# A change to a kernel

A Trainium2 kernel in Tile. Each change is traced through the code before it is run; then its result is given, and at the end why.

## The inputs

From the reference program:

~~~python
D_MODEL = 2048
BATCH = 1
SEQ = 256
DEPTH = 2
GRID_W = 64
CTX_LEN = 256
D_MIX = D_MODEL
SGU_WIDTH = D_MIX // 2
SGU_GROUPS = 8
SGU_GROUP_DIM = SGU_WIDTH // SGU_GROUPS
CHUNK = 128
ATTN_WIDTH = D_MIX - SGU_WIDTH
HEAD_DIM = 128
N_Q_HEADS = ATTN_WIDTH // HEAD_DIM
N_KV_HEADS = 2
KV_WIDTH = N_KV_HEADS * HEAD_DIM
Q_BLOCK = 128
ROPE_THETA = 10000.0
EPS = 1e-6
SPLIT_POINTS = (
    SGU_WIDTH,
    2 * SGU_WIDTH,
    3 * SGU_WIDTH,
    3 * SGU_WIDTH + ATTN_WIDTH,
    3 * SGU_WIDTH + ATTN_WIDTH + KV_WIDTH,
    3 * SGU_WIDTH + ATTN_WIDTH + 2 * KV_WIDTH,
)
KV_START = SPLIT_POINTS[3]
KV_END = SPLIT_POINTS[5]
D_IN = SPLIT_POINTS[5] + ATTN_WIDTH
kernel_name = "hybrid_sgu_gqa_prefix_dit_block"
_drawn_inputs = setup_inputs
def setup_inputs(seed: int = 0) -> dict:
    key = jax.random.key(seed)
    ks = jax.random.split(key, 16)
    f32 = jnp.float32
    nrm = lambda k, shape: jax.random.normal(k, shape, f32)
    return {
        "x": nrm(ks[0], (BATCH, SEQ, D_MODEL)),
        "c": nrm(ks[1], (BATCH, D_MODEL)),
        "ctx": nrm(ks[2], (BATCH, CTX_LEN, D_MODEL)),
        "c_ctx": nrm(ks[3], (D_MODEL,)),
        "norm_w": 1.0 + 0.02 * nrm(ks[4], (DEPTH, D_MODEL)),
        "w_mod": 0.5 * D_MODEL ** -0.5 * nrm(ks[5], (DEPTH, D_MODEL, 3 * D_MODEL)),
        "b_mod": 0.01 * nrm(ks[6], (DEPTH, 3 * D_MODEL)),
        "w_in": D_MODEL ** -0.5 * nrm(ks[7], (DEPTH, D_MODEL, D_IN)),
        "w_sgu": CHUNK ** -0.5 * nrm(ks[8], (DEPTH, SGU_GROUPS, CHUNK, CHUNK)),
        "b_sgu": 1.0 + 0.02 * nrm(ks[9], (DEPTH, SGU_GROUPS, CHUNK)),
        "v_norm_w": 1.0 + 0.02 * nrm(ks[10], (DEPTH, SGU_GROUPS, SGU_GROUP_DIM)),
        "q_norm_w": 1.0 + 0.02 * nrm(ks[11], (DEPTH, HEAD_DIM)),
        "k_norm_w": 1.0 + 0.02 * nrm(ks[12], (DEPTH, HEAD_DIM)),
        "w_out": D_MIX ** -0.5 * nrm(ks[13], (DEPTH, D_MIX, D_MODEL)),
    }
def setup_inputs(seed=0):
    import zlib
    import numpy as np
    out = dict(_drawn_inputs(seed))
    spreads = {}
    factors = {'ctx': 5.516,
     'norm_w': 8.0,
     'b_mod': 6.729,
     'b_sgu': 8.0,
     'v_norm_w': 8.0,
     'q_norm_w': 8.0,
     'k_norm_w': 8.0}
    for name, (base, spread) in spreads.items():
        noise = np.random.default_rng([zlib.crc32(name.encode()), seed]).standard_normal(out[name].shape)
        drawn = base * np.exp(spread * noise) if base else spread * noise
        out[name] = __import__('jax').numpy.asarray(drawn.astype(out[name].dtype))
    for name, factor in factors.items():
        out[name] = (out[name] * factor).astype(out[name].dtype)
    return out
~~~

## The kernel

This version passes the check below.

~~~python
from contextlib import ExitStack
import concourse.bass as bass
import concourse.tile as tile
from concourse import mybir
from concourse._compat import with_exitstack
F32 = mybir.dt.float32
F32R = mybir.dt.float32r
AF = mybir.ActivationFunctionType
ALU = mybir.AluOpType
AX = mybir.AxisListType
PSUM = bass.MemoryType.PSUM
P = 128
D = 2048
KT = D // P
SEQ = 256
CTX = 256
NTOK = SEQ + CTX
D_IN = 5632
EPS = 1e-6
HD = 128
NLAT = SEQ // P
NT = NTOK // P
LAT = (0, 1)
CTXT = (2, 3)
@with_exitstack
def mixer_kernel(ctx: ExitStack, tc: tile.TileContext, a, out):
    nc = tc.nc
    V, S, G, T = nc.vector, nc.scalar, nc.gpsimd, nc.tensor
    cp = ctx.enter_context(tc.tile_pool(name="const", bufs=1))
    u8 = ctx.enter_context(tc.tile_pool(name="u8", bufs=14))
    rawp = ctx.enter_context(tc.tile_pool(name="rawp", bufs=3))
    hlp = ctx.enter_context(tc.tile_pool(name="hlp", bufs=3))
    sp = ctx.enter_context(tc.tile_pool(name="small", bufs=2))
    accp = ctx.enter_context(tc.tile_pool(name="accp", bufs=4, space=PSUM))
    modp = ctx.enter_context(tc.tile_pool(name="modp", bufs=1, space=PSUM))
    msp = ctx.enter_context(tc.tile_pool(name="msp", bufs=3, space=PSUM))
    cnt = [0]
    def nm(s):
        cnt[0] += 1
        return f"{s}_{cnt[0]}"
    def big(shape, dt=F32, s="big"):
        return u8.tile(shape, dt, tag="u8", name=nm(s))
    def misc(s="ms"):
        return msp.tile([P, 512], F32, tag="ms", name=nm(s))
    def const(shape, s, dt=F32):
        return cp.tile(shape, dt, tag=s, name=nm(s))
    def small(shape, tag, dt=F32, bufs=None):
        kw = {} if bufs is None else {"bufs": bufs}
        return sp.tile(shape, dt, tag=tag, name=nm(tag), **kw)
    def t2(shape, s, dt=F32):
        return sp.tile(shape, dt, tag="t2", name=nm(s), bufs=13)
    def view(ap, pat, **kw):
        return ap.rearrange(pat, **kw)
    cc = const([P, KT, 2], "cc")
    nc.sync.dma_start(out=cc, in_=a["cc"])
    xt = []
    for tt in range(NT):
        t_ = big([P, D], s="x")
        src = a["x"] if tt < NLAT else a["ctx"]
        r0 = (tt % NLAT) * P
        nc.sync.dma_start(out=t_, in_=src[r0:r0 + P, :])
        xt.append(t_)
    ident = const([P, P], "ident")
    G.dma_start(out=ident, in_=a["ident"])
    sel = const([P, 2], "sel")
    G.dma_start(out=sel, in_=a["sel"])
    selg0 = const([P, 2, P], "selg0")
    G.dma_start(out=selg0, in_=a["selg"])
    selg = const([P, 2, P], "selg", F32R)
    V.tensor_copy(selg, selg0)
    nhalf = const([P, 16], "nhalf")
    V.memset(nhalf, -0.5)
    sc = const([P, KT, 32], "sc")
    V.memset(sc, 0.0)
    S.activation(sc[:, :, 0:2], cc, AF.Silu)
    def load_bc(dst, row):
        G.dma_start(out=dst, in_=row.partition_broadcast(P))
    def layer_consts(l):
        L = {}
        bm = const([P, 2 * KT], "bm")
        G.dma_start(out=bm, in_=a["bmt"][l])
        nw = const([P, KT], "nw")
        G.dma_start(out=nw, in_=a["nwt"][l])
        b1 = const([P, KT], "b1")
        V.tensor_scalar(out=b1, in0=bm[:, KT:], scalar1=1.0, scalar2=None, op0=ALU.add)
        L["bm"], L["nw"], L["b1"] = bm, nw, b1
        L["A"] = sp.tile([P, KT, 2], F32, tag="modA", name=nm("modA"))
        L["B"] = sp.tile([P, KT, 2], F32, tag="modB", name=nm("modB"))
        return L
    def layer_consts2(l, L):
        ws = const([P, 8, P], "ws")
        G.dma_start(out=ws, in_=a["wst"][l])
        bs = const([P, 8, P], "bs")
        load_bc(view(bs, "p g t -> p (g t)"), view(a["b_sgu"][l], "g t -> (g t)"))
        vn = const([P, 8], "vn")
        G.dma_start(out=vn, in_=a["vnt"][l])
        L["ws"], L["bs"], L["vn"] = ws, bs, vn
        cs = t2([P, 2, 2, HD], "cs")
        G.dma_start(out=cs, in_=a["cossin"])
        for key, wname, scl in (("k", "k_norm_w", None), ("q", "q_norm_w", HD ** -0.5)):
            w = const([P, HD], "w" + key)
            load_bc(w, a[wname][l])
            if scl is not None:
                V.tensor_scalar(out=w, in0=w, scalar1=scl, scalar2=None, op0=ALU.mult)
            C = const([P, NLAT, HD], "C" + key)
            Sn = const([P, NLAT, HD], "S" + key)
            wb = view(w, "p (o d) -> p o d", o=1).broadcast_to([P, NLAT, HD])
            V.tensor_tensor(out=C, in0=cs[:, 0], in1=wb, op=ALU.mult)
            ws4 = view(w, "p (x h d) -> p x h d", x=2, h=2)
            for h in range(2):
                for n in range(NLAT):
                    V.tensor_tensor(
                        out=view(Sn[:, n], "p (x h d) -> p x h d", x=2, h=2)[:, :, h],
                        in0=view(cs[:, 1, n], "p (x h d) -> p x h d", x=2, h=2)[:, :, h],
                        in1=ws4[:, :, 1 - h], op=ALU.mult)
            L["w" + key], L["C" + key], L["S" + key] = w, C, Sn
    def raw_piece(W, col0, g):
        r = rawp.tile([P, 4, 512], F32, tag="raw", name=nm("raw"))
        nc.sync.dma_start(
            out=r, in_=view(W[4 * g * P:(4 * g + 4) * P, col0:col0 + 512], "(k p) n -> p k n", p=P))
        return r
    def split_pieces(r):
        res = []
        for s in range(2):
            hi = hlp.tile([P, 2, 512], F32R, tag="hi", name=nm("hi"))
            lo = hlp.tile([P, 2, 512], F32R, tag="lo", name=nm("lo"))
            rs = r[:, 2 * s:2 * s + 2, :]
            S.copy(hi, rs)
            V.tensor_tensor(out=lo, in0=rs, in1=hi.bitcast(F32), op=ALU.subtract)
            res.append((hi, lo))
        return res
    def mod_items(l, col0, finish):
        st = {}
        for g in range(4):
            def one(g=g):
                if g == 0:
                    st["ps"] = modp.tile([P, 512], F32, tag="mod", name=nm("mod"))
                r = raw_piece(a["w_mod"][l], col0, g)
                with tc.high_priority(offset=400):
                    for j in range(4):
                        T.matmul(st["ps"][32 * j:32 * j + 32, :], sc[:, 4 * g + j, :], r[:, j, :],
                                 start=(g == 0), stop=(g == 3))
                    if g == 3:
                        finish(st["ps"])
            yield one
    def finish_ab(L, kind, c):
        def f(ps):
            part = t2([P, 512], "part")
            V.tensor_copy(part, ps)
            p2 = misc("ab")
            for j in range(4):
                T.matmul(p2[:, 2 * j:2 * j + 2], part[:, j * P:(j + 1) * P], sel, start=True, stop=True)
            p2v = view(p2[:, 0:8], "p (j c) -> p j c", c=2)
            k4 = slice(4 * c, 4 * c + 4)
            def bc(t_):
                return view(t_[:, k4], "p (j o) -> p j o", o=1).broadcast_to([P, 4, 2])
            if kind == "shift":
                V.tensor_tensor(out=L["B"][:, k4, :], in0=p2v, in1=bc(L["bm"]), op=ALU.add)
            else:
                V.tensor_tensor(out=L["A"][:, k4, :], in0=p2v, in1=bc(L["b1"]), op=ALU.add)
                V.tensor_tensor(out=L["A"][:, k4, :], in0=L["A"][:, k4, :], in1=bc(L["nw"]), op=ALU.mult)
        return f
    def finish_gate(l, c, streams, dst):
        def f(ps):
            hi = t2([P, 512], "parth", F32R)
            lo = t2([P, 512], "partl", F32R)
            S.copy(hi, ps)
            V.tensor_tensor(out=lo, in0=ps, in1=hi.bitcast(F32), op=ALU.subtract)
            gb = t2([P, 512], "gb")
            load_bc(gb, a["b_mod"][l, 2 * D + 512 * c:2 * D + 512 * c + 512])
            for s in streams:
                pg = misc("pg")
                T.matmul(pg, selg[:, s, :], hi, start=True, stop=False)
                T.matmul(pg, selg[:, s, :], lo, start=False, stop=True)
                V.tensor_tensor(out=dst[s], in0=pg, in1=gb, op=ALU.add)
        return f
    def ab_items(l, L, c):
        yield from mod_items(l, 512 * c, finish_ab(L, "shift", c))
        yield from mod_items(l, D + 512 * c, finish_ab(L, "scale", c))
    bgq = []
    def bg(n):
        for _ in range(n):
            if bgq:
                bgq.pop(0)()
    def three(ps, lh, rh, first, last):
        (lhi, llo), (rhi, rlo) = lh, rh
        T.matmul(ps, lhi, rhi, start=first, stop=False)
        T.matmul(ps, lhi, rlo, start=False, stop=False)
        T.matmul(ps, llo, rhi, start=False, stop=last)
    def gemm_tok(W, col0, lhs, tts, evac, order=(0, 1, 2, 3), pace=1):
        ps = {tt: accp.tile([P, 512], F32, tag="acc", name=nm("acc")) for tt in tts}
        for gi, g in enumerate(order):
            pcs = split_pieces(raw_piece(W, col0, g))
            for s in range(2):
                for tt in tts:
                    for k in range(2):
                        kt = 4 * g + 2 * s + k
                        three(ps[tt], lhs(kt, tt), (pcs[s][0][:, k, :], pcs[s][1][:, k, :]),
                              gi == 0 and s == 0 and k == 0, gi == 3 and s == 1 and k == 1)
            bg(pace)
        for tt in tts:
            evac(tt, ps[tt])
    def gemm_feat(W, col0, rhs, ntok, evac, pace=1):
        ps = [accp.tile([P, 512], F32, tag="acc", name=nm("acc")) for _ in range(4)]
        for g in range(4):
            pcs = split_pieces(raw_piece(W, col0, g))
            for s in range(2):
                for fb in range(4):
                    fs = slice(fb * P, (fb + 1) * P)
                    for k in range(2):
                        kt = 4 * g + 2 * s + k
                        three(ps[fb][:, :ntok], (pcs[s][0][:, k, fs], pcs[s][1][:, k, fs]), rhs(kt),
                              g == 0 and s == 0 and k == 0, g == 3 and s == 1 and k == 1)
            bg(pace)
        for fb in range(4):
            evac(fb, ps[fb][:, :ntok])
    def rstd_of(ss, n, mean_n):
        r = small([P, 16], "rs", bufs=6)[:, :n]
        V.tensor_scalar(out=r, in0=ss, scalar1=1.0 / mean_n, scalar2=EPS, op0=ALU.mult, op1=ALU.add)
        G.tensor_tensor(out=r, in0=r, in1=nhalf[:, :n], op=ALU.pow)
        return r
    def bc_last(ap, n, w):
        return view(ap, "p (h o) -> p h o", o=1).broadcast_to([P, n, w])
    def head_norm(q, n):
        sq = t2([P, 512], "sq")[:, :n * HD]
        S.activation(view(sq, "p (h d) -> p h d", h=n), q, AF.Square)
        ss = small([P, 16], "ss", bufs=6)[:, :n]
        V.tensor_reduce(out=ss, in_=view(sq, "p (h d) -> p h d", h=n), axis=AX.X, op=ALU.add)
        r = rstd_of(ss, n, HD)
        V.tensor_tensor(out=q, in0=q, in1=bc_last(r, n, HD), op=ALU.mult)
    def norm_rope(L, key, q, n, tt):
        head_norm(q, n)
        if tt >= NLAT:
            wb = view(L["w" + key], "p (o d) -> p o d", o=1).broadcast_to([P, n, HD])
            V.tensor_tensor(out=q, in0=q, in1=wb, op=ALU.mult)
            return
        C = view(L["C" + key][:, tt], "p (o d) -> p o d", o=1).broadcast_to([P, n, HD])
        tm = t2([P, 512], "sq")[:, :n * HD]
        t2v = view(tm, "p (h x e d) -> p h x e d", h=n, x=2, e=2)
        qv = view(q, "p h (x e d) -> p h x e d", x=2, e=2)
        Sv = view(L["S" + key][:, tt], "p (o x e d) -> p o x e d", o=1, x=2, e=2)
        for e in range(2):
            V.tensor_tensor(out=t2v[:, :, :, e], in0=qv[:, :, :, 1 - e],
                            in1=Sv[:, :, :, e].broadcast_to([P, n, 2, 32]), op=ALU.mult)
        V.tensor_tensor(out=q, in0=q, in1=C, op=ALU.mult)
        V.tensor_tensor(out=q, in0=q, in1=view(tm, "p (h d) -> p h d", h=n), op=ALU.add)
    def evac_split(hi, lo, ps):
        S.copy(hi, ps)
        V.tensor_tensor(out=lo, in0=ps, in1=hi.bitcast(F32), op=ALU.subtract)
    def prep_kv(L, kv):
        vs = big([P, 2, NT, 256], F32R, s="vs")
        for tt in range(NT):
            S.copy(vs[:, 0, tt], kv[:, tt, 256:])
            V.tensor_tensor(out=vs[:, 1, tt], in0=kv[:, tt, 256:], in1=vs[:, 0, tt].bitcast(F32),
                            op=ALU.subtract)
        kT = big([P, 2, 2, NTOK], F32R, s="kT")
        for tt in range(NT):
            k = view(kv[:, tt, 0:256], "p (h d) -> p h d", h=2)
            norm_rope(L, "k", k, 2, tt)
            ps = misc("kt")
            for h in range(2):
                T.transpose(out=ps[:, h * P:(h + 1) * P], in_=k[:, h, :], identity=ident)
            pv = view(ps[:, :256], "p (h d) -> p h d", h=2)
            ts = slice(tt * P, (tt + 1) * P)
            evac_split(kT[:, 0, :, ts], kT[:, 1, :, ts], pv)
        return kT, vs
    def attention(L, qa, kT, vs, hf, tt):
        q = qa[:, tt]
        norm_rope(L, "q", q, 4, tt)
        ps = misc("qt")
        for h in range(4):
            T.transpose(out=ps[:, h * P:(h + 1) * P], in_=q[:, h, :], identity=ident)
        qT = [t2([P, 4, P], f"qT{i}", F32R) for i in range(2)]
        evac_split(qT[0], qT[1], view(ps, "p (h d) -> p h d", h=4))
        k0 = 0 if tt < NLAT else SEQ
        nk = NTOK - k0
        nkt = nk // P
        for pair in range(2):
            pt = big([P, 2, 4, 2, P], F32R, s="pt")
            for i in range(2):
                h = 2 * pair + i
                s_ = misc("s")[:, :nk]
                three(s_, (qT[0][:, h], qT[1][:, h]), (kT[:, 0, hf, k0:], kT[:, 1, hf, k0:]), True, True)
                nmx = small([P, 1], "nmx", bufs=4)
                V.tensor_reduce(out=nmx, in_=s_, axis=AX.X, op=ALU.max, negate=True)
                p_ = t2([P, 512], "p")[:, :nk]
                sm = small([P, 1], "sm", bufs=4)
                S.activation(p_, s_, AF.Exp, bias=nmx, accum_out=sm)
                V.reciprocal(sm, sm)
                V.tensor_scalar(out=p_, in0=p_, scalar1=sm, scalar2=None, op0=ALU.mult)
                tp = misc("tp")
                for c in range(nkt):
                    T.transpose(out=tp[:, c * P:(c + 1) * P], in_=p_[:, c * P:(c + 1) * P], identity=ident)
                evac_split(pt[:, 0, :nkt, i, :], pt[:, 1, :nkt, i, :],
                           view(tp[:, :nk], "p (c q) -> p c q", c=nkt))
            o = misc("o")
            for c in range(nkt):
                kt_ = k0 // P + c
                vc = slice(hf * HD, (hf + 1) * HD)
                three(o[:, :256], (vs[:, 0, kt_, vc], vs[:, 1, kt_, vc]),
                      (view(pt[:, 0, c], "p h q -> p (h q)"), view(pt[:, 1, c], "p h q -> p (h q)")),
                      c == 0, c == nkt - 1)
            S.copy(qa[:, tt, 2 * pair:2 * pair + 2, :], view(o[:, :256], "p (h q) -> p h q", h=2))
    def gate_evac(func, buf, ntok):
        def f(fb, ps):
            t_ = t2([P, 512], "act")[:, :ntok]
            S.activation(t_, ps, func)
            b = buf[:, :, fb, :]
            V.tensor_tensor(out=b, in0=b, in1=view(t_, "p (n q) -> p n q", q=P), op=ALU.mult)
        return f
    def to_mix(buf, ntok):
        hi = big([P, 4, ntok], F32R, s="mh")
        lo = big([P, 4, ntok], F32R, s="ml")
        for fb in range(4):
            b = buf[:, :, fb, :]
            h_ = view(hi[:, fb], "p (n q) -> p n q", q=P)
            S.copy(h_, b)
            V.tensor_tensor(out=view(lo[:, fb], "p (n q) -> p n q", q=P), in0=b, in1=h_.bitcast(F32),
                            op=ALU.subtract)
        return hi, lo
    def sgu_v(L, buf, hf, nt):
        def f(tt, ps):
            b = buf[:, tt]
            S.activation(b, view(ps, "p (g d) -> p g d", g=4), AF.Gelu_apprx_tanh)
            head_norm(b, 4)
        return f
    def sgu_mix(L, buf, hf, nt):
        for g in range(4):
            gg = 4 * hf + g
            ps = misc("sg")[:, :nt * P]
            for tt in range(nt):
                T.matmul(ps[:, tt * P:(tt + 1) * P], buf[:, tt, g, :], L["ws"][:, gg, :], start=True, stop=True)
            V.scalar_tensor_tensor(
                out=buf[:, :, g, :], in0=view(ps, "p (n q) -> p n q", q=P), scalar=L["vn"][:, gg:gg + 1],
                in1=view(L["bs"][:, gg, :], "p (o q) -> p o q", o=1).broadcast_to([P, nt, P]),
                op0=ALU.mult, op1=ALU.add)
    U0, VS0, ZA0, Q0, KV0, ZB0 = 0, 1024, 2048, 3072, 4096, 4608
    L0 = layer_consts(0)
    mods0 = [list(ab_items(0, L0, c)) for c in range(4)]
    for it in mods0[0]:
        it()
    layer_consts2(0, L0)
    def row_rstd(t_, tag):
        ss = small([P, 16], "ss", bufs=6)
        for i in range(4):
            j_ = t2([P, 512], "sq")
            S.activation(j_, t_[:, 512 * i:512 * i + 512], AF.Square, accum_out=ss[:, i:i + 1])
        s1 = small([P, 16], "ss", bufs=6)[:, :1]
        V.tensor_reduce(out=s1, in_=ss[:, 0:4], axis=AX.X, op=ALU.add)
        return rstd_of(s1, 1, D)
    for tt in range(NT):
        r = row_rstd(xt[tt], tt)
        V.tensor_scalar(out=xt[tt], in0=xt[tt], scalar1=r, scalar2=None, op0=ALU.mult)
    xT = [big([P, 4, NTOK], s="xT") for _ in range(4)]
    for g in range(4):
        for tt in range(NT):
            ps = misc("xp")
            for j in range(4):
                k0 = (4 * g + j) * P
                T.transpose(out=ps[:, j * P:(j + 1) * P], in_=xt[tt][:, k0:k0 + P], identity=ident)
            eng = S.copy if tt % 2 else V.tensor_copy
            eng(xT[g][:, :, tt * P:(tt + 1) * P], view(ps, "p (j q) -> p j q", j=4))
    H = []
    kv0 = big([P, NT, 512], s="kv")
    qa0 = [big([P, NT, 4, P], s="qa") for _ in range(2)]
    dst0 = [(KV0, kv0)] + [(Q0 + 512 * i, view(qa0[i], "p n h d -> p n (h d)")) for i in range(2)]
    for g in range(4):
        hi = big([P, 4, NTOK], F32R, s="hh")
        lo = big([P, 4, NTOK], F32R, s="hl")
        for k in range(4):
            for s in range(2):
                xs = xT[g][:, k, s * SEQ:(s + 1) * SEQ]
                V.tensor_scalar(out=xs, in0=xs, scalar1=L0["A"][:, 4 * g + k, s:s + 1],
                                scalar2=L0["B"][:, 4 * g + k, s:s + 1], op0=ALU.mult, op1=ALU.add)
            S.copy(hi[:, k], xT[g][:, k])
            V.tensor_tensor(out=lo[:, k], in0=xT[g][:, k], in1=hi[:, k].bitcast(F32), op=ALU.subtract)
        H.append((hi, lo))
        nxt = list(mods0[g + 1]) if g < 3 else []
        for ci, (c0, dst) in enumerate(dst0):
            pcs = split_pieces(raw_piece(a["w_in"][0], c0, g))
            for it in nxt[3 * ci:3 * ci + 3]:
                it()
            for tt in range(NT):
                ps = accp.tile([P, 512], F32, tag="acc", name=nm("acc"))
                ts = slice(tt * P, (tt + 1) * P)
                for kk in range(4):
                    pc = pcs[kk // 2]
                    three(ps, (hi[:, kk, ts], lo[:, kk, ts]), (pc[0][:, kk % 2, :], pc[1][:, kk % 2, :]),
                          kk == 0, kk == 3)
                if g == 0:
                    V.tensor_copy(dst[:, tt], ps)
                else:
                    V.tensor_tensor(out=dst[:, tt], in0=ps, in1=dst[:, tt], op=ALU.add)
    kT, vs = prep_kv(L0, kv0)
    for hf in range(2):
        for tt in range(NT):
            attention(L0, qa0[hf], kT, vs, hf, tt)
    def rhs0(kt):
        return H[kt // 4][0][:, kt % 4, :], H[kt // 4][1][:, kt % 4, :]
    def lhs0(kt, tt):
        ts = slice(tt * P, (tt + 1) * P)
        return H[kt // 4][0][:, kt % 4, ts], H[kt // 4][1][:, kt % 4, ts]
    L1 = layer_consts(1)
    gates0 = {}
    def gate_items(l, c, streams, store):
        if l == 0:
            dst = {s: t2([P, 512], f"gate{s}") for s in streams}
        else:
            dst = {0: gl1[:, c]}
        store[c] = dst
        return list(mod_items(l, 2 * D + 512 * c, finish_gate(l, c, streams, dst)))
    ab1 = [list(mod_items(1, 512 * c + off, finish_ab(L1, kind, c)))
           for c in range(4) for kind, off in (("shift", 0), ("scale", D))]
    for i in range(7):
        bgq += ab1[i]
    w0 = a["w_in"][0]
    S2 = [None, None]
    MIX = {}
    S2[0] = big([P, NT, 4, P], s="s2")
    gemm_tok(w0, VS0, lhs0, range(NT), sgu_v(L0, S2[0], 0, NT))
    sgu_mix(L0, S2[0], 0, NT)
    gemm_feat(w0, U0, rhs0, NTOK, gate_evac(AF.Gelu_apprx_tanh, S2[0], NTOK))
    gemm_feat(w0, ZA0, rhs0, NTOK, gate_evac(AF.Silu, S2[0], NTOK))
    gemm_feat(w0, ZB0, rhs0, NTOK, gate_evac(AF.Silu, qa0[0], NTOK))
    MIX[2] = to_mix(qa0[0], NTOK)
    gemm_feat(w0, ZB0 + 512, rhs0, NTOK, gate_evac(AF.Silu, qa0[1], NTOK))
    MIX[3] = to_mix(qa0[1], NTOK)
    S2[1] = big([P, NT, 4, P], s="s2")
    gemm_tok(w0, VS0 + 512, lhs0, range(NT), sgu_v(L0, S2[1], 1, NT))
    sgu_mix(L0, S2[1], 1, NT)
    bgq += gate_items(0, 0, (0, 1), gates0)
    MIX[0] = to_mix(S2[0], NTOK)
    gemm_feat(w0, U0 + 512, rhs0, NTOK, gate_evac(AF.Gelu_apprx_tanh, S2[1], NTOK))
    gemm_feat(w0, ZA0 + 512, rhs0, NTOK, gate_evac(AF.Silu, S2[1], NTOK))
    MIX[1] = to_mix(S2[1], NTOK)
    x1 = []
    for tt in range(NT):
        t_ = big([P, D], s="x1")
        src = a["x"] if tt < NLAT else a["ctx"]
        r0 = (tt % NLAT) * P
        nc.sync.dma_start(out=t_, in_=src[r0:r0 + P, :])
        x1.append(t_)
    ss1 = [small([P, 4], f"ss1{tt}", bufs=1) for tt in range(NT)]
    def mixl0(kt, tt):
        ts = slice(tt * P, (tt + 1) * P)
        return MIX[kt // 4][0][:, kt % 4, ts], MIX[kt // 4][1][:, kt % 4, ts]
    for cn in range(4):
        if cn == 0:
            bgq += gate_items(0, 1, (0, 1), gates0) + ab1[7]
        elif cn < 3:
            bgq += gate_items(0, cn + 1, (0, 1), gates0)
        def ev(tt, ps, cn=cn):
            g_ = gates0[cn][0 if tt < NLAT else 1]
            t_ = t2([P, 512], "act")
            V.tensor_tensor(out=t_, in0=ps, in1=g_, op=ALU.mult)
            xs = x1[tt][:, 512 * cn:512 * cn + 512]
            V.tensor_tensor(out=xs, in0=xs, in1=t_, op=ALU.add)
            j_ = t2([P, 512], "sq")
            S.activation(j_, xs, AF.Square, accum_out=ss1[tt][:, cn:cn + 1])
        gemm_tok(a["w_out"][0], 512 * cn, mixl0, range(NT), ev, order=(2, 3, 0, 1), pace=2)
    def make_h(L, tts, stream):
        hs = [big([P, 8, 256], F32R, s="h1") for _ in range(4)]
        rs = []
        for tt in tts:
            s1 = small([P, 16], "ss", bufs=6)[:, :1]
            V.tensor_reduce(out=s1, in_=ss1[tt], axis=AX.X, op=ALU.add)
            rs.append(rstd_of(s1, 1, D))
        for g in range(4):
            xh = []
            for i, tt in enumerate(tts):
                x_ = t2([P, 512], f"xh{i}")
                V.tensor_scalar(out=x_, in0=x1[tt][:, 512 * g:512 * g + 512], scalar1=rs[i], scalar2=None,
                                op0=ALU.mult)
                xh.append(x_)
            for kp in range(2):
                ps = misc("hp")
                for k in range(2):
                    for i in range(2):
                        c0 = (2 * kp + k) * P
                        T.transpose(out=ps[:, (2 * k + i) * P:(2 * k + i + 1) * P], in_=xh[i][:, c0:c0 + P],
                                    identity=ident)
                for k in range(2):
                    kt = 4 * g + 2 * kp + k
                    As, Bs = L["A"][:, kt, stream:stream + 1], L["B"][:, kt, stream:stream + 1]
                    pk = ps[:, 256 * k:256 * k + 256]
                    hf_ = t2([P, 512], "act")[:, :256]
                    hi, lo = hs[kt // 8][:, kt % 8, :], hs[2 + kt // 8][:, kt % 8, :]
                    V.tensor_scalar(out=hf_, in0=pk, scalar1=As, scalar2=Bs, op0=ALU.mult, op1=ALU.add)
                    S.copy(hi, hf_)
                    V.tensor_tensor(out=lo, in0=hf_, in1=hi.bitcast(F32), op=ALU.subtract)
        return hs
    h1 = make_h(L1, LAT, 0)
    h1c = make_h(L1, CTXT, 1)
    layer_consts2(1, L1)
    gates1 = {}
    gl1 = big([P, 4, 512], s="gl1")
    for c in range(4):
        bgq += gate_items(1, c, (0,), gates1)
    def rhs1(kt):
        return h1[kt // 8][:, kt % 8, :], h1[2 + kt // 8][:, kt % 8, :]
    def lhs1(kt, tt):
        hh = h1 if tt < NLAT else h1c
        ts = slice((tt % NLAT) * P, (tt % NLAT + 1) * P)
        return hh[kt // 8][:, kt % 8, ts], hh[2 + kt // 8][:, kt % 8, ts]
    w1 = a["w_in"][1]
    qa1 = [big([P, NLAT, 4, P], s="qa") for _ in range(2)]
    kv1 = big([P, NT, 512], s="kv")
    def copy_to(dst):
        def f(tt, ps):
            S.copy(dst(tt), ps)
        return f
    for hf in range(2):
        gemm_tok(w1, Q0 + 512 * hf, lhs1, LAT, copy_to(lambda tt, hf=hf: view(qa1[hf][:, tt], "p h d -> p (h d)")))
    gemm_tok(w1, KV0, lhs1, range(NT), copy_to(lambda tt: kv1[:, tt]))
    kT, vs = prep_kv(L1, kv1)
    for hf in range(2):
        for tt in LAT:
            attention(L1, qa1[hf], kT, vs, hf, tt)
    S3 = [None, None]
    MX = {}
    for hf in range(2):
        S3[hf] = big([P, NLAT, 4, P], s="s2")
        gemm_tok(w1, VS0 + 512 * hf, lhs1, LAT, sgu_v(L1, S3[hf], hf, NLAT))
        sgu_mix(L1, S3[hf], hf, NLAT)
        gemm_feat(w1, U0 + 512 * hf, rhs1, SEQ, gate_evac(AF.Gelu_apprx_tanh, S3[hf], SEQ))
        gemm_feat(w1, ZA0 + 512 * hf, rhs1, SEQ, gate_evac(AF.Silu, S3[hf], SEQ))
        MX[hf] = to_mix(S3[hf], SEQ)
    for hf in range(2):
        gemm_feat(w1, ZB0 + 512 * hf, rhs1, SEQ, gate_evac(AF.Silu, qa1[hf], SEQ))
        MX[2 + hf] = to_mix(qa1[hf], SEQ)
    bg(100)
    def mixl1(kt, tt):
        ts = slice(tt * P, (tt + 1) * P)
        return MX[kt // 4][0][:, kt % 4, ts], MX[kt // 4][1][:, kt % 4, ts]
    for cn in range(4):
        def ev1(tt, ps, cn=cn):
            t_ = t2([P, 512], "act")
            V.tensor_tensor(out=t_, in0=ps, in1=gates1[cn][0], op=ALU.mult)
            xs = x1[tt][:, 512 * cn:512 * cn + 512]
            V.tensor_tensor(out=xs, in0=xs, in1=t_, op=ALU.add)
            nc.sync.dma_start(out=out[tt * P:(tt + 1) * P, 512 * cn:512 * cn + 512], in_=xs)
        gemm_tok(a["w_out"][1], 512 * cn, mixl1, LAT, ev1)
def _layout(inputs):
    import numpy as np
    f = lambda k: np.ascontiguousarray(inputs[k])
    x, c, ctx, c_ctx = f("x"), f("c"), f("ctx"), f("c_ctx")
    per_part = lambda v, n: np.ascontiguousarray(v.reshape(v.shape[0], n, P).transpose(0, 2, 1))
    ar = {}
    ar["x"] = x.reshape(SEQ, D)
    ar["ctx"] = ctx.reshape(CTX, D)
    ar["cc"] = np.ascontiguousarray(np.stack([c.reshape(KT, P).T, c_ctx.reshape(KT, P).T], axis=-1))
    ar["w_mod"], ar["w_in"], ar["w_out"] = f("w_mod"), f("w_in"), f("w_out")
    b_mod = f("b_mod")
    ar["b_mod"] = b_mod
    ar["bmt"] = per_part(b_mod[:, :2 * D], 2 * KT)
    ar["nwt"] = per_part(f("norm_w"), KT)
    ar["wst"] = np.ascontiguousarray(f("w_sgu").transpose(0, 3, 1, 2))
    ar["b_sgu"] = f("b_sgu")
    ar["vnt"] = np.ascontiguousarray(f("v_norm_w").transpose(0, 2, 1))
    ar["q_norm_w"], ar["k_norm_w"] = f("q_norm_w"), f("k_norm_w")
    ar["ident"] = np.eye(P, dtype=np.float32)
    sel = np.zeros((P, 2), np.float32)
    selg = np.zeros((P, 2, P), np.float32)
    for j in range(4):
        for s in range(2):
            sel[32 * j + s, s] = 1.0
            selg[32 * j + s, s, :] = 1.0
    ar["sel"], ar["selg"] = sel, selg
    half = HD // 4
    inv = np.float32(10000.0) ** (-np.arange(0, HD // 2, 2, dtype=np.float32) / np.float32(HD // 2))
    t = np.arange(SEQ)
    ang_r = (t // 64).astype(np.float32)[:, None] * inv[None, :]
    ang_c = (t % 64).astype(np.float32)[:, None] * inv[None, :]
    ang = np.concatenate([ang_r, ang_r, ang_c, ang_c], axis=-1)
    sign = np.concatenate([-np.ones(half), np.ones(half), -np.ones(half), np.ones(half)]).astype(np.float32)
    cs = np.stack([np.cos(ang), np.sin(ang) * sign]).astype(np.float32)
    ar["cossin"] = np.ascontiguousarray(cs.reshape(2, NLAT, P, HD).transpose(2, 0, 1, 3))
    return ar
def kernel(**inputs):
    import concourse.bacc as bacc
    from concourse.bass_utils import run_bass_kernel_spmd
    nc = bacc.Bacc("TRN2", target_bir_lowering=False, num_devices=1)
    arrays, a = {}, {}
    for k, v in _layout(inputs).items():
        arrays["in_" + k] = v
        a[k] = nc.dram_tensor("in_" + k, v.shape, mybir.dt.from_np(v.dtype), kind="ExternalInput").ap()
    out = nc.dram_tensor("out", (SEQ, D), F32, kind="ExternalOutput").ap()
    with tile.TileContext(nc) as tc:
        mixer_kernel(tc, a, out)
    r = run_bass_kernel_spmd(nc, [arrays], core_ids=[0])
    return r.results[0]["out"].reshape(1, SEQ, D)
~~~

## The check

Each version is built for the chip and then run in the instruction-level simulator with its race detector on. The run must end, and the outputs must be finite and agree with the reference within bounds. A version can fail by a data race, a semaphore race, a deadlock, NaN or inf, wrong values, a read of memory that it has not written, or a refusal by the build. The simulator fills memory that was never written with NaN and refuses most reads of bytes that still belong to an earlier tile. Tile gives a tile its slot at its first write; tiles of one tag take their slots in the order in which the code first writes them, while other ready work may be reordered; a deadlock over slots is found when the kernel is built.

## Change 1, to the kernel above

~~~diff
--- before.py
+++ after.py
@@ -27,7 +27,7 @@
     nc = tc.nc
     V, S, G, T = nc.vector, nc.scalar, nc.gpsimd, nc.tensor
     cp = ctx.enter_context(tc.tile_pool(name="const", bufs=1))
-    u8 = ctx.enter_context(tc.tile_pool(name="u8", bufs=14))
+    u8 = ctx.enter_context(tc.tile_pool(name="u8", bufs=13))
     rawp = ctx.enter_context(tc.tile_pool(name="rawp", bufs=3))
     hlp = ctx.enter_context(tc.tile_pool(name="hlp", bufs=3))
     sp = ctx.enter_context(tc.tile_pool(name="small", bufs=2))
@@ -48,7 +48,7 @@
         kw = {} if bufs is None else {"bufs": bufs}
         return sp.tile(shape, dt, tag=tag, name=nm(tag), **kw)
     def t2(shape, s, dt=F32):
-        return sp.tile(shape, dt, tag="t2", name=nm(s), bufs=13)
+        return sp.tile(shape, dt, tag="t2", name=nm(s), bufs=10)
     def view(ap, pat, **kw):
         return ap.rearrange(pat, **kw)
     cc = const([P, KT, 2], "cc")
@@ -160,14 +160,12 @@
                 V.tensor_tensor(out=L["A"][:, k4, :], in0=p2v, in1=bc(L["b1"]), op=ALU.add)
                 V.tensor_tensor(out=L["A"][:, k4, :], in0=L["A"][:, k4, :], in1=bc(L["nw"]), op=ALU.mult)
         return f
-    def finish_gate(l, c, streams, dst):
+    def finish_gate(l, c, streams, dst, gb):
         def f(ps):
             hi = t2([P, 512], "parth", F32R)
             lo = t2([P, 512], "partl", F32R)
             S.copy(hi, ps)
             V.tensor_tensor(out=lo, in0=ps, in1=hi.bitcast(F32), op=ALU.subtract)
-            gb = t2([P, 512], "gb")
-            load_bc(gb, a["b_mod"][l, 2 * D + 512 * c:2 * D + 512 * c + 512])
             for s in streams:
                 pg = misc("pg")
                 T.matmul(pg, selg[:, s, :], hi, start=True, stop=False)
@@ -276,7 +274,7 @@
         nk = NTOK - k0
         nkt = nk // P
         for pair in range(2):
-            pt = big([P, 2, 4, 2, P], F32R, s="pt")
+            pt = u8.tile([P, 2, 4, 2, P], F32R, tag="pt", name=nm("pt"), bufs=2)
             for i in range(2):
                 h = 2 * pair + i
                 s_ = misc("s")[:, :nk]
@@ -408,7 +406,13 @@
         else:
             dst = {0: gl1[:, c]}
         store[c] = dst
-        return list(mod_items(l, 2 * D + 512 * c, finish_gate(l, c, streams, dst)))
+        gb = t2([P, 512], "gb")
+        its = list(mod_items(l, 2 * D + 512 * c, finish_gate(l, c, streams, dst, gb)))
+        def first(it=its[0]):
+            nc.sync.dma_start(
+                out=gb, in_=a["b_mod"][l, 2 * D + 512 * c:2 * D + 512 * c + 512].partition_broadcast(P))
+            it()
+        return [first] + its[1:]
     ab1 = [list(mod_items(1, 512 * c + off, finish_ab(L1, kind, c)))
            for c in range(4) for kind, off in (("shift", 0), ("scale", D))]
     for i in range(7):
~~~

### Trace

1. Hunks, in order.
   - `u8` pool: default `bufs` 14 → 13, for tag `u8`.
   - `t2`: tag `t2` in `small`, `bufs` 13 → 10.
   - `finish_gate`: takes `gb` as a parameter and loses its own tile and its `load_bc` on the GpSimd queue.
   - `attention`: `pt` leaves tag `u8` for tag `pt` of the same pool, `bufs=2`.
   - `gate_items`: calls `t2` for `gb`, and a wrapper `first` issues the `b_mod` DMA on `nc.sync` before the group's first item.

2. Space, in bytes per partition.
   - const: 128 cc, 512 ident, 32 sel, 2048 for selg0 and selg, 64 nhalf, 2048 sc, 256 for bm/nw/b1, 8192 for ws and bs, 32 vn, 1024 for wk and wq, 4096 for the C and S tables. Sum 18432.
   - rawp 3 × 8192 = 24576. hlp 6 × 4096 = 24576.
   - small without `t2`: modA 256, modB 256, rs 384, ss 384, nmx 128, sm 128, ss1 four × 32 = 128. Sum 1664.
   - `t2`: 10 × 2048 = 20480.
   - u8 pool: (13 + 2) × 8192 = 122880.
   - Total 212608. The Trainium skill's SBUF page gives about 208 KiB usable on trn2 (224 minus the 16 KiB descriptor scratch), which is 212992. It fits narrowly; the "about" leaves a small doubt.

3. `gb`: who writes it before its read? `first` runs `nc.sync.dma_start(out=gb, ...)`, then item g=0. Item g=3 runs `finish`, which reads `in1=gb`. The list keeps that order in `bgq`, and the loop default `it=its[0]` binds the right item. Source and destination are both F32, so no cast is involved, and a plain copy is legal on the sync queue. A partition broadcast repeats only the source. Each call makes a new `gb`, so nothing stale is read. Closed by the call order inside `first`.

4. `t2` with 10 slots: what stays live for long? In layer 0's output projection these are gates of at most two columns (4 tiles), one or two `gb`, then `hi`, `lo`, `part`, `act` and `sq`. That is about 10 at the most pessimistic. The short ones are freed by their own next reader: `act` by the add into `xs`, `sq` by its own activation. In attention, two `qT`, a `p` or two and `sq` stay well below 10. No cycle appears from this count alone.

5. `pt` with two slots: each pair writes one `pt`, reads it in the `o` matmuls, and is done. `pt` of pair 2 waits for pair 0's matmuls, which depend on nothing later. Same shape, same dtype, 8 KiB. Closed by `three(o[:, :256], ...)` as the last reader.

6. Tag `u8` with 13 slots: does every live set fit? Start.
   - `x` ×4 and `xT` ×4: 8 live, then the four `x` go.
   - The `g` loop writes `hh0`, `hl0`, then `kv0`, `qa0[0]`, `qa0[1]`. g=0: xT 4 + 2 + 3 = 9. g=1: 3 + 4 + 3 = 10. g=2: 2 + 6 + 3 = 11. g=3: 1 + 8 + 3 = 12.
   - After the loop: H 8, `kv0`, two `qa0` = 11.
   - `prep_kv`: `vs` makes 12, `kT` 13, with `kv0` still read by `norm_rope`. Exactly 13, so it fits.
   - Attention: `kv0` is gone, 12 live, and `pt` is now elsewhere. Fits.

7. Same question, from `S2[0]` on. After attention `vs` and `kT` are free: H 8 and `qa0` 2 = 10.
   - `S2[0]`: 11.
   - `MIX[2] = to_mix(qa0[0], NTOK)`: `mh` 12, `ml` 13, while `qa0[0]` is read. Then `qa0[0]` is free: 12.
   - `MIX[3] = to_mix(qa0[1], NTOK)`: `mh` 13. Then `ml` is first written by `V.tensor_tensor(out=view(lo[:, fb]...), in0=b, ...)`, and it would be the 14th.
   
   The thirteen holders are H (8), `S2[0]`, `qa0[1]`, the two `MIX[2]` tiles, and the new `mh`.

8. Can any holder be released before `ml` has its slot?
   - `qa0[1]`: `b = buf[:, :, fb, :]` is an input of that very subtraction. No.
   - `mh`: read by the subtraction as `h_.bitcast(F32)` and later by `w_out`. No.
   - `MIX[2]`: read by `mixl0` in the `w_out` gemms, which also need `MIX[3]` in every PSUM group (`order=(2, 3, 0, 1)`). No.
   - `S2[0]`: last read in `MIX[0] = to_mix(S2[0], NTOK)`, whose `mh` comes after this `ml` in the tag's order. No.
   - H: read by `gemm_tok(w0, VS0 + 512, ...)`, then by the `U0 + 512` and `ZA0 + 512` gemms. Could these run ahead? The first fills four `acc` tiles, and there are four `acc` slots. They are emptied by `sgu_v`, whose `S.activation(b, ...)` is the first write of `S2[1]`, a `u8` tile behind `ml`. So `acc` stays full, the next gemms get no PSUM, and H stays held.

9. A check of the counting against the passing code: at 14 slots, `ml` of `MIX[3]` is exactly the 14th. Then `qa0[1]` goes (13) and `S2[1]` makes 14. `MIX[0]` would want 16, which seems too many. It is resolved: with `S2[1]` held, `U0 + 512` and `ZA0 + 512` depend on no `MIX[0]` tile, since their evacuation writes only `S2[1]` and `t2` tiles. They finish, H's eight slots come free, and `MIX[0]` follows. So 14 is the smallest count that works, and moving `pt` out relieved only the attention phase (12 + 2), not this one.

10. Remaining place, layer 1: `x1` ×4, `h1` and `h1c` 8 make 12; `gl1`, `qa1`, `kv1` and the rest are heavier still, but the schedule stops before them in layer 0, so they decide nothing.

11. Weighing. The space sum fits narrowly. The moved `gb` is written before its read. The shortage in tag `u8` at `MIX[3]`'s `ml` holds on every schedule: 14 tiles must coexist and 13 slots exist, with each holder waiting, directly or through `acc`, on that write. Slot deadlocks are found while the kernel is built, so the forecast is a deadlock there; the lesser risk is a refusal for space, should the limit lie below 212608 bytes.

Verdict before the run: it deadlocks (chance of passing: 4 in 100).

### Result

The version deadlocked.

~~~text
DeadlockException: Deadlock detected!
Tile ws_1097_6268 (needed by I-6269, InstDMACopy from kernel.py::92) is waiting for a slot of tag 'ws' of pool 'const' (bufs=1); all of that tag's slots are held by ws_31_177.
Tile bs_1098_6270 (needed by I-6271, InstDMACopy from kernel.py::77) is waiting for a slot of tag 'bs' of pool 'const' (bufs=1); all of that tag's slots are held by bs_32_179.
Tile vn_1099_6272 (needed by I-6273, InstDMACopy from kernel.py::96) is waiting for a slot of tag 'vn' of pool 'const' (bufs=1); all of that tag's slots are held by vn_33_181.
Tile ml_710_3877 (needed by I-3879, InstTensorTensor from kernel.py::316) is waiting for a slot of tag 'u8' of pool 'u8' (bufs=13); all of that tag's slots are held by hh_135_650, hh_178_933, hh_221_1216, hh_92_367, hl_136_651, hl_179_934, hl_222_1217, hl_93_368, mh_672_3585, mh_709_3876, ml_673_3586, qa_91_366, s2_519_2410.
Tile acc_764_4230 (needed by I-4244, InstMatmult from kernel.py::185) is waiting for a slot of tag 'acc' of pool 'accp' (bufs=4); all of that tag's slots are held by acc_712_3887, acc_713_3888, acc_714_3889, acc_715_3890.
Tile hi_778_4305 (needed by I-4307, InstTensorCopy from kernel.py::128) is waiting for a slot of tag 'hi' of pool 'hlp' (bufs=3); all of that tag's slots are held by hi_769_4236, hi_771_4240, hi_776_4301.
Tile raw_792_4485 (needed by I-4486, InstDMACopy from kernel.py::119) is waiting for a slot of tag 'raw' of pool 'rawp' (bufs=3); all of that tag's slots are held by raw_775_4299, raw_781_4363, raw_787_4427.
If the tiles on a line above must be live at the same time, raise bufs= for their tag or give some of them another tag.
  line 592, in kernel: with tile.TileContext(nc) as tc:
~~~

## Trying a fix

Steps 7 to 9 found it: ml_710_3877 is the fourteenth tile of tag `u8`, whose thirteen holders the message lists. The default of 13 is the fault. A repair must restore 14 slots; taking one from `pt` keeps the space total.

~~~diff
--- before.py
+++ after.py
@@ -28,5 +28,5 @@
     V, S, G, T = nc.vector, nc.scalar, nc.gpsimd, nc.tensor
     cp = ctx.enter_context(tc.tile_pool(name="const", bufs=1))
-    u8 = ctx.enter_context(tc.tile_pool(name="u8", bufs=13))
+    u8 = ctx.enter_context(tc.tile_pool(name="u8", bufs=14))
     rawp = ctx.enter_context(tc.tile_pool(name="rawp", bufs=3))
     hlp = ctx.enter_context(tc.tile_pool(name="hlp", bufs=3))
@@ -275,5 +275,5 @@
         nkt = nk // P
         for pair in range(2):
-            pt = u8.tile([P, 2, 4, 2, P], F32R, tag="pt", name=nm("pt"), bufs=2)
+            pt = u8.tile([P, 2, 4, 2, P], F32R, tag="pt", name=nm("pt"), bufs=1)
             for i in range(2):
                 h = 2 * pair + i
~~~

With 14 slots `ml` gets its slot, and layer 1 fits too: two `x1`, eight `h1`, `gl1`, two `qa1` and `kv1` make 14. One `pt` suffices, since its last reader, the `o` matmuls, needs no later `pt`. The pool stays at 15 tiles of 8192 bytes, total 212608. The risks are the narrow space and `t2` at 10 in layers the deadlock hid, where about seven to nine are counted. A pass is likely. Chance of passing: 86 in 100.

The patched version passed the check.

The run confirms that 14 `u8` slots, one `pt` slot, ten `t2` slots and the 212608 bytes pass together; no hunk ran alone, and the patched version was not run on a chip. It cures the fault, giving up the cut to 13 and the overlap of two `pt` tiles. "A repair must restore 14 slots" is too strong: layer 0's `to_mix` calls could wait for `H`'s last gemm, when twelve tiles are live.

## Why change 1 failed

The rule, from the check's text: a tag has `bufs` slots, handed out in the code's order of first writes, so a tile blocked on a slot also blocks each later tile of its tag. If every holder's release needs the blocked write itself or such a later one, directly or through another tag's slots, here `acc`, nothing moves. Before the change the fourteenth slot took this `ml`, after which `qa0[1]` could leave and `S2[1]` could be written.

On a chip. The build stops while the instructions are being ordered, so no program exists and nothing reaches a chip.

The trace in hindsight. The forecast was right. Step 7 decided it, and step 8 closed the release of `H` through `acc`.

Step 9's "smallest count that works" holds for this code order with all `MIX` tiles in `u8`, not for every arrangement.

Step 10 calls `gl1`, `qa1`, `kv1` and the rest "heavier still" than 12 without counting releases, which overstates `kv1`. `x1[2]` and `x1[3]` are last read by `make_h(L1, CTXT, 1)`, leaving 10; `gl1` and `qa1` make 13. The `KV0` matmuls can then release the four `h1c` tiles before `kv1` is written, giving 9 + 1 = 10. The forecast of the try, which adds up 14 there, counts the same tiles without that release.

Later, `ml` of `MX[1]` is a fourteenth beside two `x1`, `gl1`, four `h1`, two `qa1`, the two `MX[0]` tiles, `S3[1]` and `mh`. Even 13 slots would not deadlock there, since the `ZB0` gemms evacuate into `qa1`, need no new `u8` tile and release the `h1` tiles.

The patched version keeps the same space total, so its pass settles the doubt on 212608 bytes, and with it those on ten `t2` slots and the moved `gb`.

To carry over. When a tag loses a slot, even if one kind of tile moved out of it, recount the live tiles at every peak of that tag, and for each holder ask whether its last reader waits, directly or through another tag's slots, on the blocked tile's own first write or on one queued behind it.
